# Ordering of the interleaved late modulation columns in the token stage: chunk loads, PSUM bank sharing and the final transpose

A Trainium2 kernel in raw Bass, reviewed for correctness before it was run.

## The reference

~~~python
import jax, jax.numpy as jnp
from jax import lax
import numpy as np
D_MODEL = 1024
BATCH = 1
SEQ = 128
DEPTH = 1
DEC_BATCH = 1
DEC_SEQ = 2048
PAST_LEN = 256
GRID_W = 64
CONV_W = 256
CONV_K = 3
RWKV_HEADS = 8
RWKV_HEAD = 64
RWKV_W = RWKV_HEADS * RWKV_HEAD
LORA_DECAY = 64
LORA_A = 64
LORA_GATE = 128
N_DIR = 2
GN_EPS = 64e-5
SGU_GROUPS = 4
SGU_W = 256
SGU_GROUP_W = SGU_W // SGU_GROUPS
CHUNK = 128
N_BRANCH = 3
IN_SIZES = (CONV_W, CONV_W, CONV_W,
            RWKV_W, RWKV_W, RWKV_W,
            N_DIR * LORA_DECAY, N_DIR * LORA_A, LORA_GATE,
            SGU_W, SGU_W,
            N_BRANCH * D_MODEL)
IN_OFFSETS = tuple(np.cumsum(IN_SIZES)[:-1].tolist())
IN_COLS = sum(IN_SIZES)
N_EXPERTS = 16
N_GROUPS = 4
GROUP_SIZE = N_EXPERTS // N_GROUPS
TOP_K = 2
D_EXPERT = 256
MOE_BLOCK = 128
NORM_EPS = 1e-6
N_MOD = 6
kernel_name = "hybrid_flow_conv_rwkv7_sgu_moe_step"
def _normal(k, shape, scale):
    return scale * jax.random.normal(k, shape, jnp.float32)
def rms_norm(x, g):
    x32 = x.astype(jnp.float32)
    y = x32 * lax.rsqrt(jnp.mean(x32 * x32, axis=-1, keepdims=True) + NORM_EPS)
    return (y * g.astype(jnp.float32)).astype(x.dtype)
def layer_norm(x, g, b):
    x32 = x.astype(jnp.float32)
    mu = jnp.mean(x32, axis=-1, keepdims=True)
    var = jnp.mean(jnp.square(x32 - mu), axis=-1, keepdims=True)
    y = (x32 - mu) * lax.rsqrt(var + NORM_EPS)
    return (y * g.astype(jnp.float32) + b.astype(jnp.float32)).astype(x.dtype)
def short_conv3(x, w, grid):
    rows, cols = grid
    B, T, C = x.shape
    xp = jnp.pad(x.reshape(B, rows, cols, C), ((0, 0), (0, 0), (1, 1), (0, 0)))
    y = w[0] * xp[:, :, :-2] + w[1] * xp[:, :, 1:-1] + w[2] * xp[:, :, 2:]
    return y.reshape(B, T, C)
def rwkv7_bidirectional(r, k, v, w_lo, a_lo, g_lo, s0, w0, w2, a0, a2, g2, k_k, k_a, r_k, lnx_w, lnx_b):
    f32 = jnp.float32
    B, T, C = r.shape
    H, N = RWKV_HEADS, RWKV_HEAD
    r, k, v = r.astype(f32), k.astype(f32), v.astype(f32)
    w_logit = w0.astype(f32) + jnp.einsum('btdr,drc->btdc', jnp.tanh(w_lo.astype(f32)), w2.astype(f32))
    decay = jnp.exp(-jnp.exp(-jax.nn.softplus(-w_logit) - 0.5))
    a = jax.nn.sigmoid(a0.astype(f32) + jnp.einsum('btdr,drc->btdc', a_lo.astype(f32), a2.astype(f32)))
    g = jax.nn.sigmoid(g_lo.astype(f32)) @ g2.astype(f32)
    kk = (k * k_k.astype(f32)).reshape(B, T, H, N)
    kk = (kk / jnp.maximum(jnp.sqrt(jnp.sum(kk * kk, axis=-1, keepdims=True)), 1e-12)).reshape(B, T, C)
    k_dir = k[:, :, None, :] * (1.0 + (a - 1.0) * k_a.astype(f32))
    kka = kk[:, :, None, :] * a
    def to_scan(t):
        fwd, bwd = (t, t) if t.ndim == 3 else (t[:, :, 0], t[:, :, 1])
        st = jnp.stack([fwd, jnp.flip(bwd, axis=1)], axis=2).reshape(B, T, N_DIR, H, N)
        return jnp.moveaxis(st, 1, 0)
    xs = (to_scan(r), to_scan(decay), to_scan(k_dir), to_scan(v), to_scan(kk), to_scan(kka))
    def step(S, inp):
        r_t, w_t, k_t, v_t, kk_t, kka_t = inp
        sa = jnp.einsum('bdhvk,bdhk->bdhv', S, kk_t)
        S = (S * w_t[..., None, :] - sa[..., :, None] * kka_t[..., None, :]
             + v_t[..., :, None] * k_t[..., None, :])
        return S, jnp.einsum('bdhvk,bdhk->bdhv', S, r_t)
    s_final, ys = lax.scan(step, s0.astype(f32), xs)
    ys = jnp.moveaxis(ys, 0, 1)
    y = ys[:, :, 0] + jnp.flip(ys[:, :, 1], axis=1)
    mu = jnp.mean(y, axis=-1, keepdims=True)
    var = jnp.mean(jnp.square(y - mu), axis=-1, keepdims=True)
    yn = ((y - mu) * lax.rsqrt(var + GN_EPS)).reshape(B, T, C) * lnx_w.astype(f32) + lnx_b.astype(f32)
    rk = (r[:, :, None, :] * k_dir * r_k.astype(f32).reshape(C)).reshape(B, T, N_DIR, H, N).sum(-1).sum(2)
    bonus = (rk[..., None] * v.reshape(B, T, H, N)).reshape(B, T, C)
    return (yn + bonus) * g, s_final
def spatial_gating(u, v, ln_g, ln_b, ws, bs):
    B, T, _ = v.shape
    vn = layer_norm(v, ln_g, ln_b).reshape(B, T // CHUNK, CHUNK, SGU_GROUPS, SGU_GROUP_W)
    mixed = jnp.einsum('gpq,bnqgc->bnpgc', ws, vn) + jnp.swapaxes(bs, 0, 1)[:, :, None]
    return u * mixed.reshape(B, T, SGU_W)
def parallel_mixer(h, s0, grid, lp):
    B, T, _ = h.shape
    z = h @ lp['w_in']
    cb, cc, cx, r, k, v, w_lo, a_lo, g_lo, su, sv, gates = jnp.split(z, IN_OFFSETS, axis=-1)
    y_conv = cb * short_conv3(cc * cx, lp['conv_w'], grid)
    y_rwkv, s_final = rwkv7_bidirectional(
        r, k, v, w_lo.reshape(B, T, N_DIR, LORA_DECAY), a_lo.reshape(B, T, N_DIR, LORA_A), g_lo, s0,
        lp['rwkv_w0'], lp['rwkv_w2'], lp['rwkv_a0'], lp['rwkv_a2'], lp['rwkv_g2'],
        lp['rwkv_k_k'], lp['rwkv_k_a'], lp['rwkv_r_k'], lp['rwkv_lnx_w'], lp['rwkv_lnx_b'])
    y_sgu = spatial_gating(su, sv, lp['sgu_ln_g'], lp['sgu_ln_b'], lp['sgu_ws'], lp['sgu_bs'])
    g_conv, g_rwkv, g_sgu = jnp.split(jax.nn.sigmoid(gates.astype(jnp.float32)).astype(h.dtype), N_BRANCH, axis=-1)
    merged = (g_conv * (y_conv @ lp['proj_conv'])
              + g_rwkv * (y_rwkv.astype(h.dtype) @ lp['proj_rwkv'])
              + g_sgu * (y_sgu @ lp['proj_sgu']))
    return merged @ lp['w_out'], s_final
def routed_moe(h, router_w, router_b, w1, w3, w2):
    B, T, D = h.shape
    hf = h.reshape(B * T, D)
    n_tok = B * T
    scores = jax.nn.sigmoid(hf.astype(jnp.float32) @ router_w.astype(jnp.float32))
    biased = (scores + router_b.astype(jnp.float32)).reshape(n_tok, N_GROUPS, GROUP_SIZE)
    group_score = lax.top_k(biased, TOP_K)[0].sum(-1)
    g_sel = jnp.argmax(group_score, axis=-1).astype(jnp.int32)
    in_group = jnp.take_along_axis(biased, g_sel[:, None, None], axis=1)[:, 0]
    local = lax.top_k(in_group, TOP_K)[1].astype(jnp.int32)
    expert_idx = g_sel[:, None] * GROUP_SIZE + local
    gate = jnp.take_along_axis(scores, expert_idx, axis=1)
    gate = (gate / jnp.sum(gate, axis=-1, keepdims=True)).astype(h.dtype)
    nk = n_tok * TOP_K
    flat_e = expert_idx.reshape(nk)
    order = jnp.argsort(flat_e).astype(jnp.int32)
    sorted_e = flat_e[order]
    counts = jnp.bincount(flat_e, length=N_EXPERTS).astype(jnp.int32)
    padded = (counts + MOE_BLOCK - 1) // MOE_BLOCK * MOE_BLOCK
    pad_end = jnp.cumsum(padded)
    pad_start = pad_end - padded
    start = jnp.cumsum(counts) - counts
    dest = (pad_start[sorted_e] + jnp.arange(nk, dtype=jnp.int32) - start[sorted_e]).astype(jnp.int32)
    n_blocks = -(-nk // MOE_BLOCK) + N_EXPERTS
    n_rows = n_blocks * MOE_BLOCK
    src_token = jnp.full((n_rows,), n_tok, jnp.int32).at[dest].set(order // TOP_K)
    block_expert = jnp.minimum(
        jnp.searchsorted(pad_end, jnp.arange(n_blocks, dtype=jnp.int32) * MOE_BLOCK, side='right'),
        N_EXPERTS - 1)
    x_rows = jnp.concatenate([hf, jnp.zeros((1, D), hf.dtype)], axis=0)[src_token]
    x_rows = x_rows.reshape(n_blocks, MOE_BLOCK, D)
    def block_ffn(args):
        xb, e = args
        return (jax.nn.silu(xb @ w1[e]) * (xb @ w3[e])) @ w2[e]
    y_rows = lax.map(block_ffn, (x_rows, block_expert)).reshape(n_rows, D)
    dest_of_assign = jnp.zeros((nk,), jnp.int32).at[order].set(dest)
    y = jnp.sum(y_rows[dest_of_assign].reshape(n_tok, TOP_K, D) * gate[..., None], axis=1)
    return y.reshape(B, T, D)
def trunk_layer(x, mod, s0, grid, lp, router_w, router_b):
    sh1, sc1, ga1, sh2, sc2, ga2 = jnp.split(mod[:, None, :], N_MOD, axis=-1)
    h = rms_norm(x, lp['norm1_g']) * (1 + sc1) + sh1
    mix, s_final = parallel_mixer(h, s0, grid, lp)
    x = x + ga1 * mix
    h = rms_norm(x, lp['norm2_g']) * (1 + sc2) + sh2
    x = x + ga2 * routed_moe(h, router_w, router_b, lp['exp_w1'], lp['exp_w3'], lp['exp_w2'])
    return x, s_final
def setup_inputs(seed: int = 0) -> dict:
    key = jax.random.key(seed)
    ks = iter(jax.random.split(key, 40))
    L, D, H, N = DEPTH, D_MODEL, RWKV_HEADS, RWKV_HEAD
    return {
        'x_prompt': _normal(next(ks), (BATCH, SEQ, D), 1.0),
        'x_sample': _normal(next(ks), (DEC_BATCH, DEC_SEQ, D), 1.0),
        'state_rwkv': _normal(next(ks), (DEC_BATCH, L, N_DIR, H, N, N), 0.5),
        'c': _normal(next(ks), (DEC_BATCH, D), 1.0),
        'c_ctx': _normal(next(ks), (D,), 1.0),
        'norm1_g': 1.0 + _normal(next(ks), (L, D), 0.02),
        'norm2_g': 1.0 + _normal(next(ks), (L, D), 0.02),
        'final_g': 1.0 + _normal(next(ks), (D,), 0.02),
        'ada_w': _normal(next(ks), (L, D, N_MOD * D), 0.5 * D ** -0.5),
        'ada_b': _normal(next(ks), (L, N_MOD * D), 0.02),
        'w_in': _normal(next(ks), (L, D, IN_COLS), D ** -0.5),
        'conv_w': _normal(next(ks), (L, CONV_K, CONV_W), CONV_K ** -0.5),
        'rwkv_w0': _normal(next(ks), (L, N_DIR, RWKV_W), 0.5),
        'rwkv_w2': _normal(next(ks), (L, N_DIR, LORA_DECAY, RWKV_W), 0.5 * LORA_DECAY ** -0.5),
        'rwkv_a0': _normal(next(ks), (L, N_DIR, RWKV_W), 0.1),
        'rwkv_a2': _normal(next(ks), (L, N_DIR, LORA_A, RWKV_W), 0.5 * LORA_A ** -0.5),
        'rwkv_g2': _normal(next(ks), (L, LORA_GATE, RWKV_W), LORA_GATE ** -0.5),
        'rwkv_k_k': 1.0 + _normal(next(ks), (L, RWKV_W), 0.1),
        'rwkv_k_a': 1.0 + _normal(next(ks), (L, RWKV_W), 0.1),
        'rwkv_r_k': _normal(next(ks), (L, H, N), 0.1),
        'rwkv_lnx_w': 1.0 + _normal(next(ks), (L, RWKV_W), 0.02),
        'rwkv_lnx_b': _normal(next(ks), (L, RWKV_W), 0.02),
        'sgu_ln_g': 1.0 + _normal(next(ks), (L, SGU_W), 0.02),
        'sgu_ln_b': _normal(next(ks), (L, SGU_W), 0.02),
        'sgu_ws': _normal(next(ks), (L, SGU_GROUPS, CHUNK, CHUNK), CHUNK ** -0.5),
        'sgu_bs': 1.0 + _normal(next(ks), (L, SGU_GROUPS, CHUNK), 0.1),
        'proj_conv': _normal(next(ks), (L, CONV_W, D), CONV_W ** -0.5),
        'proj_rwkv': _normal(next(ks), (L, RWKV_W, D), RWKV_W ** -0.5),
        'proj_sgu': _normal(next(ks), (L, SGU_W, D), SGU_W ** -0.5),
        'w_out': _normal(next(ks), (L, D, D), D ** -0.5),
        'router_w': _normal(next(ks), (D, N_EXPERTS), D ** -0.5),
        'router_b': _normal(next(ks), (N_EXPERTS,), 0.01),
        'exp_w1': _normal(next(ks), (L, N_EXPERTS, D, D_EXPERT), D ** -0.5),
        'exp_w3': _normal(next(ks), (L, N_EXPERTS, D, D_EXPERT), D ** -0.5),
        'exp_w2': _normal(next(ks), (L, N_EXPERTS, D_EXPERT, D), D_EXPERT ** -0.5),
    }
def reference(x_prompt, x_sample, state_rwkv, c, c_ctx, norm1_g, norm2_g, final_g, ada_w, ada_b, w_in,
              conv_w, rwkv_w0, rwkv_w2, rwkv_a0, rwkv_a2, rwkv_g2, rwkv_k_k, rwkv_k_a, rwkv_r_k,
              rwkv_lnx_w, rwkv_lnx_b, sgu_ln_g, sgu_ln_b, sgu_ws, sgu_bs, proj_conv, proj_rwkv, proj_sgu,
              w_out, router_w, router_b, exp_w1, exp_w3, exp_w2):
    ctx_grid = (1, x_prompt.shape[1])
    rows = x_sample.shape[1] // GRID_W
    lat_grid = (rows, GRID_W)
    x_ctx, x_lat = x_prompt, x_sample
    s_ctx0 = jnp.zeros((x_prompt.shape[0], N_DIR, RWKV_HEADS, RWKV_HEAD, RWKV_HEAD), jnp.float32)
    new_states = []
    for l in range(DEPTH):
        lp = {
            'norm1_g': norm1_g[l], 'norm2_g': norm2_g[l], 'w_in': w_in[l], 'conv_w': conv_w[l],
            'rwkv_w0': rwkv_w0[l], 'rwkv_w2': rwkv_w2[l], 'rwkv_a0': rwkv_a0[l], 'rwkv_a2': rwkv_a2[l],
            'rwkv_g2': rwkv_g2[l], 'rwkv_k_k': rwkv_k_k[l], 'rwkv_k_a': rwkv_k_a[l], 'rwkv_r_k': rwkv_r_k[l],
            'rwkv_lnx_w': rwkv_lnx_w[l], 'rwkv_lnx_b': rwkv_lnx_b[l],
            'sgu_ln_g': sgu_ln_g[l], 'sgu_ln_b': sgu_ln_b[l], 'sgu_ws': sgu_ws[l], 'sgu_bs': sgu_bs[l],
            'proj_conv': proj_conv[l], 'proj_rwkv': proj_rwkv[l], 'proj_sgu': proj_sgu[l], 'w_out': w_out[l],
            'exp_w1': exp_w1[l], 'exp_w3': exp_w3[l], 'exp_w2': exp_w2[l],
        }
        mod_ctx = (jax.nn.silu(c_ctx) @ ada_w[l] + ada_b[l])[None]
        mod_lat = jax.nn.silu(c) @ ada_w[l] + ada_b[l]
        x_ctx, s_ctx = trunk_layer(x_ctx, mod_ctx, s_ctx0, ctx_grid, lp, router_w, router_b)
        x_lat, _ = trunk_layer(x_lat, mod_lat, state_rwkv[:, l], lat_grid, lp, router_w, router_b)
        new_states.append(s_ctx)
    y_prompt = rms_norm(x_ctx, final_g)
    y_sample = rms_norm(x_lat, final_g)
    new_state_rwkv = jnp.stack(new_states, axis=1).astype(x_prompt.dtype)
    return (y_prompt, y_sample, new_state_rwkv)
_drawn_inputs = setup_inputs
def setup_inputs(seed=0):
    import zlib
    import numpy as np
    out = dict(_drawn_inputs(seed))
    spreads = {}
    factors = {'state_rwkv': 8.0,
     'final_g': 8.3,
     'rwkv_k_k': 15.721,
     'rwkv_lnx_w': 32.901,
     'rwkv_lnx_b': 37.729,
     'sgu_ln_g': 21.577,
     'sgu_ln_b': 18.395,
     'norm2_g': 4.069,
     'sgu_bs': 3.933}
    for name, (base, spread) in spreads.items():
        noise = np.random.default_rng([zlib.crc32(name.encode()), seed]).standard_normal(out[name].shape)
        drawn = base * np.exp(spread * noise) if base else spread * noise
        out[name] = __import__('jax').numpy.asarray(drawn.astype(out[name].dtype))
    for name, factor in factors.items():
        out[name] = (out[name] * factor).astype(out[name].dtype)
    return out
~~~

## The kernel before

This version failed with a data race:

~~~text
PsumBankConflict: PSUM bank conflict (core 0): PE WRITE(a_ps) and the earlier Activation READ(a_ps) both use PSUM bank 2, partitions 0-31, and nothing orders them: the earlier instruction is Activation instruction #11 and engine PE is only synchronized with Activation instructions through #8. Two engines may not access one 2048-byte PSUM bank within the same 32-partition quadrant at the same time, reads included and whether or not their bytes overlap (here partitions 0-127 on Activation and 0-127 on PE): the bank is one single-ported RAM per partition and the hardware does not arbitrate. On trn2 the NEFF runs to completion and NRT reports TRAINIUM_NC_ERROR_TYPE_PSUM_COLLISION (NRT_EXEC_COMPLETED_WITH_ERR, code 1004), a colliding read can return corrupted data and a colliding Activation or DVE write is mostly dropped; measured for every pairing of a PE write, an Activation read or write and a DVE read or write in one block, clean across quadrants and across banks. Order the two with a semaphore wait, or put them on different banks. (neuron-cc's scheduler fences such pairs, in a pass concourse does not run; Tile serializes the accesses to each PSUM bank.)
Prior Instruction I-416 : ACT Activation out=[dt.float32@a_glo_set:[[128, 128], [1, 128]]] in=[dt.float32@a_ps_set+1280:[[4096, 128], [1, 128]], 0, 1, 0] func=ActivationFunctionType.Sigmoid  update:S[a_lo_ok]++1
[cut]
~~~

Parts that the change does not touch are left out, as marked.

~~~python
from contextlib import ExitStack
import numpy as np
import concourse.bass as bass
from concourse import mybir
F32 = mybir.dt.float32
U32, I32 = mybir.dt.uint32, mybir.dt.int32
ALU = mybir.AluOpType
ACT = mybir.ActivationFunctionType
X_AXIS = mybir.AxisListType.X
P = 128
D = 1024
KD = D // P
NT = 17
LAT = 16
H, N = 8, 64
W = H * N
NEXP = 16
FE = 256
EPS = 1e-6
GN_EPS = 64e-5
DECAY = float(np.exp(-0.5))
CB, CC, CX = 0, 256, 512
CR, CK, CV = 768, 1280, 1792
CWLO, CALO, CGLO, CSU, CSV, CGATE = 2304, 2432, 2560, 2688, 2944, 3200
IDENT, LOW, UP, LOWI, UPI = range(5)
CUMI = (5, 6)
IND = 7
ONE = P - 1
START = 8
NCONST = 12
SB = 32
HR = SB // 2
NB = (NT * P * 2 + NEXP * (P - 1)) // P
ROUTE_COLS = 20 + NT + NB + NEXP * NEXP + NT
ROUTE_OH = 24
WSLOTS = 4
EARLY = 3
# ... lines 38 to 67 left out
def over_tiles(e, step):
    for t in range(2):
        step(t, t, 0, 3)
    with e.Fori(1, LAT // 2 - 1) as j:
        step(j * 2, 0, j, 3)
        step(j * 2 + 1, 1, j, 3)
    for t in range(LAT - 2, NT):
        step(t, t % 2, t // 2, LAT - t)
class Sems:
    def __init__(self, nc, ctx):
        self.nc, self.taken = nc, []
        ctx.callback(self.clear)
    def __call__(self, name):
        self.taken.append(self.nc.alloc_semaphore(name=name))
# ... lines 82 to 85 left out
def stage_tokens(nc, io, scr, K):
    with ExitStack() as ctx:
        def sb(name, shape):
            return ctx.enter_context(nc.sbuf_tensor(name, shape, F32))
        sem = Sems(nc, ctx)
        ps = ctx.enter_context(nc.psum_tensor("a_ps", [P, 8, 512], F32))
# ... lines 92 to 102 left out
        X = [sb(f"a_x{b}", [P, D]) for b in range(2)]
# ... lines 104 to 111 left out
        WLO, ALO, GLO = sb("a_wlo", [P, P]), sb("a_alo", [P, P]), sb("a_glo", [P, P])
# ... lines 113 to 115 left out
        CBSU = sb("a_cbsu", [P, 4, P])
# ... lines 117 to 119 left out
        SV = sb("a_sv", [P, 256])
# ... lines 121 to 141 left out
        part = sb("a_part", [P, 4, P])
        ones = sb("a_ones", [P, 2])
        modT = sb("a_modT", [P, 2, 32])
        late_b, late_m, late, ind = (aw[0:64, i, :] for i in range(4))
        B_T, B_F1, B_F2, B_F3, B5, B6, B7 = 0, 2, 3, 4, 5, 6, 7
        s = {n: sem("a_" + n) for n in (
            "prm_in", "ssx_ok", "ms_ok", "xrt_ok", "rc_ok", "xm_ok", "xn_ok", "hT_ps", "hT_ok",
            "F1", "F2", "F3", "lo_ok", "cc_ok", "cbsu_ok", "pc_ok", "yc_ok", "conv_ok",
            "K", "R", "V", "SV", "WL0", "AL0", "WL1", "AL1", "G", "MIX",
            "k_ok", "r_ok", "v_ok", "sv_ok", "kk0_ok", "ksq_ok", "n2_ok", "st_ok", "mv_ok", "var_ok", "sq_ok",
            "sqm_ok", "kk_ok", "vn_ok", "vg_ok", "vb_ok", "m1_ok", "tw0", "ta0", "tw1", "ta1",
            "sg0", "sg1", "ag0", "ag1", "ka0", "ka1", "am0", "am1", "kd0", "kd1",
            "s1", "s2", "s3", "rk_ok", "bm_ok", "bonus_ok", "g_ok", "mix_ok", "sgu_ok",
            "stA", "stD0", "stD1", "stO", "stC",
            "ident_in", "c_in", "rows_in", "cT", "rowsT", "sig_ok", "sil_ok", "ada_ps", "pt_ok", "mod_ok", "gs_ok",
            "ones_ok", "aw_in", "acc_ok", "part_ok", "late_ps", "late_T", "late_in", "turn_ps", "late_b", "late_ok", "stL")}
        ada_in = [sem(f"a_ada_in{i}") for i in range(2)]
        GROUPS = {"F1": ((CWLO, CSU),), "K": ((CK, CV),), "SV": ((CSV, CGATE),), "F2": ((CC, CR),),
                  "F3": ((CB, CC), (CSU, CSV)), "R": ((CR, CK),), "V": ((CV, CWLO),)}
        win_in = {name: sem("a_win_in_" + name) for name in GROUPS}
        x_in = [sem(f"a_x_in{b}") for b in range(2)]
        st_h = [sem(f"a_st_h{b}") for b in range(2)]
        def tile_of(ap, t):
            return ap[bass.ds(t, 1)].rearrange("a p n -> (a p) n")
        with nc.Block() as block:
            @block.sync
            def _(sp):
                def load_x(t, b):
                    sp.dma_start(X[b][:, :], tile_of(io["x_all"], t)).then_inc(x_in[b], 16)
                ada = io["ada_w"].rearrange("(k p) n -> p k n", p=P)
                w_v = io["w_in"].rearrange("(k p) n -> p k n", p=P)
                def load_ada(n):
                    sp.dma_start(cw[n % 2], ada[:, :, n * 512:(n + 1) * 512]).then_inc(ada_in[n % 2], 16)
                def load_group(name):
                    for lo, hi in GROUPS[name]:
                        sp.dma_start(win[:, :, lo:hi], w_v[:, :, lo:hi]).then_inc(win_in[name], 16)
                def load_late(c):
                    at = 2 * D + c * P
                    sp.dma_start(aw[:, :, :], ada[:, :, bass.ds(at, P)]).then_inc(s["aw_in"], 16)
                sp.dma_start(K["ident"][:, :], io["consts"][:, IDENT, :]).then_inc(s["ident_in"], 16)
                sp.dma_start(crow, io["c_all"].rearrange("v (k p) -> (v k) p", p=P)).then_inc(s["c_in"], 16)
                sp.dma_start(prow[0:16, :], io["ada_b"][0:2 * D].rearrange("(k p) -> k p", p=P)).then_inc(s["rows_in"], 16)
                sp.dma_start(prow[16:24, :], io["norm1_g"].rearrange("(k p) -> k p", p=P)).then_inc(s["rows_in"], 16)
                sp.dma_start(prow[24:30, :], io["conv_w"].rearrange("c (k p) -> (c k) p", p=P)).then_inc(s["rows_in"], 16)
                load_x(0, 0)
                load_ada(0)
                load_ada(1)
                load_group("F1")
                for n in (2, 3):
                    sp.wait_ge(s["ada_ps"], n - 1)
                    load_ada(n)
                load_group("K")
                load_x(1, 1)
                loads = [(lw[:, :], io["rwkv_w2"]), (la[:, :], io["rwkv_a2"]), (lg[:, :], io["rwkv_g2"]),
                         (prm[:, 0, :], io["rwkv_w0"][0].partition_broadcast(P)),
                         (prm[:, 1, :], io["rwkv_w0"][1].partition_broadcast(P)),
                         (prm[:, 2, :], io["rwkv_a0"][0].partition_broadcast(P)),
                         (prm[:, 3, :], io["rwkv_a0"][1].partition_broadcast(P)),
                         (prm[:, 4, :], io["rwkv_k_k"].partition_broadcast(P)),
                         (prm[:, 5, :], io["rwkv_k_a"].partition_broadcast(P)),
                         (prm[:, 6, :], io["rwkv_r_k"].partition_broadcast(P)),
                         (lng[:, :], io["sgu_ln_g"].partition_broadcast(P)),
                         (lnb[:, :], io["sgu_ln_b"].partition_broadcast(P)),
                         (lxb[:, :], io["rwkv_lnx_b"].partition_broadcast(P)),
                         (wsT[:, :, :], io["sgu_wsT"])]
                for g in range(4):
                    loads.append((bsb[64 * (g % 2):64 * (g % 2) + 64, g // 2, :],
                                  io["sgu_bs"][g].partition_broadcast(64)))
                for name in ("SV", "F2"):
                    load_group(name)
                for dst, src in loads:
                    sp.dma_start(dst, src).then_inc(s["prm_in"], 16)
                for name in ("F3", "R", "V"):
                    load_group(name)
                load_late(0)
                def step(t, b, n, left):
                    last = left == 0
                    if left >= 2:
                        after(sp, s["xn_ok"], t)
                        load_x(t + 2, b)
                    if left > 0:
                        sp.wait_ge(s["ident_in"], 16)
                        after(sp, s["part_ok"], t, 2)
                        load_late(t * 2 + 1)
                    else:
                        sp.wait_ge(s["late_b"], 1)
                        sp.dma_start(ind, io["consts"][0:64, IND, :]).then_inc(s["late_in"], 16)
                        for v in range(2):
                            sp.dma_start(late_b[32 * v:32 * v + 32, :], io["ada_b"][2 * D:].rearrange("(k p) -> k p", p=P))\
                                .then_inc(s["late_in"], 16)
                            sp.dma_start(late_m[32 * v + 16:32 * v + 24, :], io["norm2_g"].rearrange("(k p) -> k p", p=P))\
                                .then_inc(s["late_in"], 16)
                    sp.wait_ge(s["ident_in"], 16)
                    after(sp, s["hT_ok"], t, 2)
                    sp.dma_start(tile_of(scr["h"], t), hT[b][:, :, :].rearrange("p k n -> p (k n)"))\
                        .then_inc(st_h[b], 16)
                    after(sp, s["conv_ok"], t)
                    after(sp, s["sgu_ok"], t)
                    sp.dma_start(tile_of(scr["cs"], t), oC[:, :, :].rearrange("p k n -> p (k n)")).then_inc(s["stC"], 16)
                    if left > 1:
                        sp.wait_ge(s["ident_in"], 16)
                        sp.wait_ge(s["part_ok"], t * 4 + 4)
                        load_late(t * 2 + 2)
                    sp.wait_ge(s["ident_in"], 16)
                    after(sp, s["r_ok"], t)
                    after(sp, s["v_ok"], t)
                    after(sp, s["kk_ok"], t)
                    sp.dma_start(tile_of(scr["A"], t), oA[:, :, :].rearrange("p k n -> p (k n)")).then_inc(s["stA"], 16)
                    for d in range(2):
                        after(sp, s[f"sg{d}"], t)
                        after(sp, s[f"ka{d}"], t)
                        after(sp, s[f"kd{d}"], t)
                        sp.dma_start(tile_of(scr[f"D{d}"], t), oD[d][:, :, :].rearrange("p k n -> p (k n)"))\
                            .then_inc(s[f"stD{d}"], 16)
                    after(sp, s["g_ok"], t)
                    after(sp, s["bonus_ok"], t)
                    sp.dma_start(tile_of(scr["O"], t), oO[:, :, :].rearrange("p k n -> p (k n)")).then_inc(s["stO"], 16)
                over_tiles(sp, step)
                sp.wait_ge(s["late_ok"], 1)
                sp.dma_start(scr["late"], late).then_inc(s["stL"], 16)
                sp.wait_ge(s["stL"], 16)
                for name in ("stC", "stA", "stD0", "stD1", "stO"):
                    sp.wait_ge(s[name], 16 * NT)
                sp.wait_ge(st_h[0], 16 * 9)
                sp.wait_ge(st_h[1], 16 * 8)
            @block.scalar
            def _(act):
                def sum_squares(t, b, n):
                    after(act, x_in[b], n, 16)
                    freed(act, s["hT_ps"], t)
                    nc.scalar.activation(junk[:, :], X[b][:, :], ACT.Square, accum_out=ssx[:, :])\
                        .then_inc(s["ssx_ok"], 1)
                def evacuate_h(t, b, v):
                    after(act, s["hT_ps"], t)
                    for k in range(4):
                        ins = nc.scalar.activation(hT[b][:, k, :], ps[:, B_T, k * P:(k + 1) * P], ACT.Identity,
                                                   bias=K["pt"][:, v * 48 + k:v * 48 + k + 1],
                                                   scale=K["gs"][:, 0, v, k:k + 1])
                    ins.then_inc(s["hT_ok"], 1)
                act.wait_ge(s["cT"], 1)
                nc.scalar.activation(sig[:, :], ps[:, B5, 0:16], ACT.Sigmoid).then_inc(s["sig_ok"], 1)
                sum_squares(0, 0, 0)
                act.wait_ge(s["ms_ok"], 1)
                nc.scalar.activation(sqs[:, 9:10], sqi[:, 9:10], ACT.Sqrt).then_inc(s["xrt_ok"], 1)
                act.wait_ge(s["gs_ok"], 2)
                evacuate_h(0, 0, 0)
                def step(t, b, n, left):
                    last = left == 0
                    if not last:
                        sum_squares(t + 1, 1 - b, n + b)
                    after(act, s["F1"], t)
                    nc.scalar.activation(WLO[:, :], ps[:, B_F1, 0:P], ACT.Tanh)
                    nc.scalar.activation(ALO[:, :], ps[:, B_F1, P:2 * P], ACT.Copy)
                    nc.scalar.activation(GLO[:, :], ps[:, B_F1, 2 * P:3 * P], ACT.Sigmoid).then_inc(s["lo_ok"], 1)
                    after(act, s["F2"], t)
                    freed(act, s["pc_ok"], t)
                    nc.scalar.activation(CCs[:, :, :].rearrange("p a n -> p (a n)"), ps[:, B_F2, 0:256], ACT.Copy)\
                        .then_inc(s["cc_ok"], 1)
                    after(act, s["F3"], t)
                    freed(act, s["conv_ok"], t)
                    freed(act, s["sgu_ok"], t)
                    nc.scalar.activation(CBSU[:, :, :].rearrange("p a n -> p (a n)"), ps[:, B_F3, :], ACT.Copy)\
                        .then_inc(s["cbsu_ok"], 1)
                    after(act, s["K"], t)
                    freed(act, s["kd1"], t)
# ... lines 307 to 335 left out
            def _(dve):
# ... lines 337 to 347 left out
                def late_part(c, i, at):
# ... lines 349 to 351 left out
                    for k in range(KD):
                        for v in range(2):
# ... lines 354 to 356 left out
                            else:
                                dve.wait_ge(s["acc_ok"], at * 14 + 2 * (k - 1) + v + 1)
                                ins = nc.vector.scalar_tensor_tensor(own, aw[:, k, :], sil[:, 8 * v + k:8 * v + k + 1], own,
                                                                     ALU.mult, ALU.add)
                            ins.then_inc(s["acc_ok"] if k < KD - 1 else s["part_ok"], 1)
                nc.vector.memset(ones[:, :], 1.0).then_inc(s["ones_ok"], 1)
                dve.wait_ge(s["sig_ok"], 1)
# ... lines 364 to 387 left out
                def step(t, b, n, left):
# ... lines 389 to 393 left out
                    else:
                        dve.wait_ge(s["part_ok"], 4 * LAT)
                        nc.vector.memset(late_m, 1.0).then_inc(s["late_b"], 1)
                    after(dve, s["cc_ok"], t)
# ... lines 398 to 440 left out
                    if not last:
                        after(dve, s["late_ps"], t)
                        nc.vector.tensor_copy(modT[:, :, bass.ds(t * 2, 2)],
                                              ps[:, B_F1, 384:388].rearrange("p (c v) -> p v c", v=2)).then_inc(s["late_T"], 1)
                    after(dve, s["V"], t)
                    freed(dve, s["stA"], t, 16)
# ... lines 447 to 498 left out
                pool.wait_ge(s["prm_in"], 16 * 18)
                def step(t, b, n, left):
                    last = left == 0
                    g = nc.gpsimd
                    after(pool, s["k_ok"], t)
                    freed(pool, s["kk_ok"], t)
                    g.tensor_tensor(kk0[:, :], Ks[:, :], prm[:, kkb, :], ALU.mult).then_inc(s["kk0_ok"], 1)
                    freed(pool, s["am1"], t)
                    g.tensor_tensor(m1[:, :], Ks[:, :], prm[:, kab, :], ALU.mult).then_inc(s["m1_ok"], 1)
                    after(pool, s["cbsu_ok"], t)
                    pool.wait_ge(s["yc_ok"], t * 6 + 6)
                    freed(pool, s["stC"], t, 16)
                    g.tensor_tensor(oC[:, 0:2, :], CBSU[:, 0:2, :], Yc[:, :, :], ALU.mult).then_inc(s["conv_ok"], 1)
                    after(pool, s["vn_ok"], t)
                    g.tensor_tensor(vg[:, :], vn[:, :], lng[:, :], ALU.mult).then_inc(s["vg_ok"], 1)
                    after(pool, s["vg_ok"], t)
                    freed(pool, s["MIX"], t)
                    g.tensor_tensor(vb[:, :], vg[:, :], lnb[:, :], ALU.add).then_inc(s["vb_ok"], 1)
                    after(pool, s["kk_ok"], t)
                    for d in range(2):
                        after(pool, s[f"ag{d}"], t)
                        freed(pool, s[f"stD{d}"], t, 16)
                        g.tensor_tensor(oD[d][:, 1, :], oA[:, 1, :], ag[d][:, :], ALU.mult).then_inc(s[f"ka{d}"], 1)
                        after(pool, s[f"am{d}"], t)
                        g.tensor_tensor(oD[d][:, 0, :], am[:, :], Ks[:, :], ALU.add).then_inc(s[f"kd{d}"], 1)
                    after(pool, s["kd1"], t)
                    freed(pool, s["rk_ok"], t)
                    g.tensor_tensor(rsum[:, :], oD[0][:, 0, :], oD[1][:, 0, :], ALU.add).then_inc(s["s1"], 1)
                    after(pool, s["s1"], t)
                    after(pool, s["r_ok"], t)
                    g.tensor_tensor(rsum[:, :], rsum[:, :], oA[:, 0, :], ALU.mult).then_inc(s["s2"], 1)
                    after(pool, s["s2"], t)
                    g.tensor_tensor(rsum[:, :], rsum[:, :], prm[:, rkb, :], ALU.mult).then_inc(s["s3"], 1)
                    after(pool, s["rk_ok"], t)
                    after(pool, s["v_ok"], t)
                    freed(pool, s["stO"], t, 16)
                    g.tensor_tensor(oO[:, 0, :].rearrange("p (h n) -> p h n", h=H),
                                    oA[:, 2, :].rearrange("p (h n) -> p h n", h=H),
                                    rk8[:, :].unsqueeze(2).broadcast_to([P, H, N]), ALU.mult).then_inc(s["bm_ok"], 1)
                    after(pool, s["bm_ok"], t)
                    g.tensor_tensor(oO[:, 0, :], oO[:, 0, :], lxb[:, :], ALU.add).then_inc(s["bonus_ok"], 1)
                    after(pool, s["mix_ok"], t)
                    g.tensor_tensor(oC[:, 2:4, :], CBSU[:, 2:4, :], mixs[:, :, :], ALU.mult).then_inc(s["sgu_ok"], 1)
                over_tiles(pool, step)
            @block.tensor
            def _(pe):
                def transposes(t):
                    after(pe, s["xn_ok"], t)
                    freed(pe, s["hT_ok"], t, 2)
                    for k in range(KD):
                        ins = nc.tensor.transpose(ps[:, B_T + k // 4, (k % 4) * P:(k % 4 + 1) * P],
                                                  Xn[:, k * P:(k + 1) * P], ident)
                    ins.then_inc(s["hT_ps"], 1)
                def by_feature(bank, cols, b):
                    for j, c in enumerate(cols):
                        for k in range(KD):
                            ins = nc.tensor.matmul(ps[:, bank, j * P:(j + 1) * P], win[:, k, c:c + P], hT[b][:, k, :],
                                                   start=k == 0, stop=k == KD - 1)
                    return ins
                def by_token(bank, c, width, b):
                    for k in range(KD):
                        ins = nc.tensor.matmul(ps[:, bank, 0:width], hT[b][:, k, :], win[:, k, c:c + width],
                                               start=k == 0, stop=k == KD - 1)
                    return ins
                pe.wait_ge(s["ident_in"], 16)
                pe.wait_ge(s["c_in"], 16)
                nc.tensor.transpose(ps[:, B5, 0:16], crow, K["ident"][0:16, 0:16]).then_inc(s["cT"], 1)
                pe.wait_ge(s["rows_in"], 48)
                nc.tensor.transpose(ps[:, B6, 0:30], prow, K["ident"][0:30, 0:30]).then_inc(s["rowsT"], 1)
                transposes(0)
                pe.wait_ge(s["sil_ok"], 1)
                both = sil[:, :].rearrange("p (v k) -> p k v", v=2)
                for n in range(4):
                    pe.wait_ge(ada_in[n % 2], 16 * (n // 2 + 1))
                    for j in range(4):
                        a = 2 * (4 * n + j)
                        for k in range(KD):
                            ins = nc.tensor.matmul(ps[:, B7, a:a + 2], cw[n % 2][:, k, j * P:(j + 1) * P], both[:, k, :],
                                                   start=k == 0, stop=k == KD - 1)
                    ins.then_inc(s["ada_ps"], 1)
                def late_sums(t):
                    pe.wait_ge(s["part_ok"], t * 4 + 4)
                    freed(pe, s["late_T"], t)
                    for i in range(4):
                        ins = nc.tensor.matmul(ps[:, B_F1, 384 + i:385 + i], part[:, i, :], ones[:, 0:1], start=True, stop=True)
                    ins.then_inc(s["late_ps"], 1)
                def step(t, b, n, left):
                    last = left == 0
                    def weights(name):
                        if isinstance(t, int) and t == 0:
                            pe.wait_ge(win_in[name], 16 * len(GROUPS[name]))
                    after(pe, s["hT_ok"], t, 2)
                    freed(pe, s["lo_ok"], t)
                    weights("F1")
                    by_feature(B_F1, (CWLO, CALO, CGLO), b).then_inc(s["F1"], 1)
                    freed(pe, s["mix_ok"], t)
                    weights("K")
                    by_token(B5, CK, W, b).then_inc(s["K"], 1)
                    freed(pe, s["ta1"], t)
                    weights("SV")
                    by_token(B6, CSV, 256, b).then_inc(s["SV"], 1)
                    freed(pe, s["pc_ok"], t)
                    weights("F2")
                    by_feature(B_F2, (CC, CC + P, CX, CX + P), b).then_inc(s["F2"], 1)
                    freed(pe, s["cbsu_ok"], t)
                    weights("F3")
                    by_feature(B_F3, (CB, CB + P, CSU, CSU + P), b).then_inc(s["F3"], 1)
                    if not last:
                        late_sums(t)
                    else:
                        pe.wait_ge(s["late_T"], LAT)
                        nc.tensor.transpose(ps[0:64, B_F1, 384:512], modT[:, :, :].rearrange("p v c -> p (v c)"), ident)\
                            .then_inc(s["turn_ps"], 1)
                    freed(pe, s["g_ok"], t)
                    weights("R")
                    by_token(B7, CR, W, b).then_inc(s["R"], 1)
                    after(pe, s["k_ok"], t)
                    weights("V")
                    by_token(B5, CV, W, b).then_inc(s["V"], 1)
                    if isinstance(t, int) and t == 0:
                        pe.wait_ge(s["prm_in"], 16 * 18)
                    after(pe, s["lo_ok"], t)
                    after(pe, s["sv_ok"], t)
                    nc.tensor.matmul(ps[:, B6, :], WLO[0:64, :], lw[0:64, :], start=True, stop=True).then_inc(s["WL0"], 1)
                    after(pe, s["r_ok"], t)
                    nc.tensor.matmul(ps[:, B7, :], ALO[0:64, :], la[0:64, :], start=True, stop=True).then_inc(s["AL0"], 1)
                    if not last:
                        transposes(t + 1)
                    after(pe, s["v_ok"], t)
                    nc.tensor.matmul(ps[:, B5, :], WLO[64:128, :], lw[64:128, :], start=True, stop=True)\
                        .then_inc(s["WL1"], 1)
                    after(pe, s["tw0"], t)
                    nc.tensor.matmul(ps[:, B6, :], ALO[64:128, :], la[64:128, :], start=True, stop=True)\
                        .then_inc(s["AL1"], 1)
                    after(pe, s["ta0"], t)
                    nc.tensor.matmul(ps[:, B7, :], GLO[:, :], lg[:, :], start=True, stop=True).then_inc(s["G"], 1)
                    after(pe, s["vb_ok"], t)
                    after(pe, s["tw1"], t)
                    for g in range(4):
                        q = 64 * (g % 2)
                        ins = nc.tensor.matmul(ps[q:q + 64, B5, (g // 2) * P:(g // 2 + 1) * P],
                                               vb[:, g * 64:(g + 1) * 64], wsT[:, g, :], start=True, stop=True)
                    ins.then_inc(s["MIX"], 1)
                over_tiles(pe, step)
def stage_scan(nc, io, scr, K):
    with ExitStack() as ctx:
        def sb(name, shape):
            return ctx.enter_context(nc.sbuf_tensor(name, shape, F32))
        def each(name, shape):
            return [sb(f"b_{name}{d}", shape) for d in range(2)]
        def each2(name, shape):
            return [[sb(f"b_{name}{d}{b}", shape) for b in range(2)] for d in range(2)]
        sem = Sems(nc, ctx)
        ps = ctx.enter_context(nc.psum_tensor("b_ps", [P, 8, 512], F32))
        const = sb("b_const", [P, NCONST, P])
        ident = K["ident"][:, :]
        F = each("f", [P, 5, W])
        FR, FKK, FKD, FKA, FSG = range(5)
        V = each2("v", [P, W])
        EI, EN, EX = each("ei", [P, W]), each("en", [P, W]), each("ex", [P, W])
        PM, fac = each2("pm", [P, 4, 2]), each("fac", [P, 4])
        Qt, Rt = each("q", [P, W]), each("r", [P, W])
        Bt, Kt = each2("b", [P, W]), each2("k", [P, W])
        QT = each2("qT", [P, 4, P])
        RT, BT, KT = each("rT", [P, 4, P]), each("bT", [P, 4, P]), each("kT", [P, 4, P])
        Ar, AT = each("ar", [P, H, P]), sb("b_at", [P, H, P])
        AL5, AL6 = each("al5", [P, H, P]), each("al6", [P, H, P])
        ArbT, AqkT, ArkT = (each(n, [P, H, P]) for n in ("arbT", "aqkT", "arkT"))
        TZ, TI, TIT, U = (each(n, [P, H, P]) for n in ("tz", "ti", "tiT", "u"))
        Xs, Us, Yo = each("xs", [P, W]), each("us", [P, W]), each("yo", [P, W])
        Shd, SN = each("shd", [P, 4, P]), each("sn", [P, 4, N])
        TA, TT, tmp = sb("b_ta", [P, SB, SB]), sb("b_tt", [P, HR, SB]), sb("b_tmp", [P, HR * HR])
        def per_dir(name, n=2):
            return [sem(f"b_{name}{d}") for d in range(n)]
        def per_group(name):
            return [[sem(f"b_{name}{d}{g}") for g in range(2)] for d in range(2)]
        const_in, s0_in, s_out, clear_ok = sem("b_const_in"), sem("b_s0_in"), sem("b_s_out"), sem("b_clear_ok")
        f_in = per_dir("f_in")
        v_in = per_group("v_in")
        cum_ps, e_ok, x_ok, kx_ok = per_dir("cum_ps"), per_dir("e_ok"), per_dir("x_ok"), per_dir("kx_ok")
        pm_ps, pm_ok, fac_ok = per_dir("pm_ps"), per_dir("pm_ok"), per_dir("fac_ok")
        q_ok, r_ok, b_ok, k_ok = per_dir("q_ok"), per_dir("r_ok"), per_dir("b_ok"), per_dir("k_ok")
        qT_ps, rT_ps, bT_ps, kT_ps = per_dir("qT_ps"), per_dir("rT_ps"), per_dir("bT_ps"), per_dir("kT_ps")
        qT_ok, rT_ok, bT_ok, kT_ok = per_dir("qT_ok"), per_dir("rT_ok"), per_dir("bT_ok"), per_dir("kT_ok")
        a_ps, ar_ok = per_group("a_ps"), per_group("ar_ok")
        arb_ps, aqk_ps, ark_ps = per_group("arb_ps"), per_group("aqk_ps"), per_group("ark_ps")
        arb_ok, aqk_ok, ark_ok = per_group("arb_ok"), per_group("aqk_ok"), per_group("ark_ok")
        at_ok = sem("b_at_ok")
        a_st, ta_in, tt0_ok, tm_ok, ts_ok, tt_st = (sem("b_" + n) for n in (
            "a_st", "ta_in", "tt0_ok", "tm_ok", "ts_ok", "tt_st"))
        tz_in = per_dir("tz_in")
        al5_ok, al6_ok = per_dir("al5_ok"), per_dir("al6_ok")
        turn_ok, u5_ps, u5_ok, w5_ps, tr5_ok = (per_group(n) for n in ("turn_ok", "u5_ps", "u5_ok", "w5_ps", "tr5_ok"))
# ... lines 692 to 695 left out
        GROUPS = [(d, g) for g in range(2) for d in range(2)]
        PAIRS = [((0, 0), (1, 1)), ((1, 0), (0, 1))]
        NS = SB - 1
        LO, HI = [slice(0, 64), slice(64, P)], [slice(64, P), slice(0, 64)]
# ... lines 700 to 703 left out
        def tile_at(d, q):
            if isinstance(q, int) and q == LAT:
                return LAT
            return q if d == 0 else 15 - q
        def heads(g):
# ... lines 709 to 719 left out
        with nc.Block() as block:
            @block.sync
            def _(sp):
# ... lines 723 to 774 left out
                def step(q, b, n, left):
                    first = isinstance(q, int) and q == 0
                    one = [tile_at(d, q + 1 if left > 1 else LAT) for d in range(2)]
                    two = [tile_at(d, q + 2 if left > 2 else LAT) for d in range(2)]
                    past = [q - 1, 16 - q]
                    if left > 2 and not isinstance(q, int):
# ... lines 781 to 801 left out
                for d in range(2):
                    after(sp, y_ok[d], LAT)
                    sp.dma_start(tile_of(scr[f"Y{d}"], LAT), Yo[d][:, :]).then_inc(y_st[d], 16)
                    sp.wait_ge(s_ok[d], 1)
                    sp.dma_start(io["state_new"][d], SN[d][:, :, :]).then_inc(s_out, 16)
# ... lines 807 to 1240 left out
def stage_merge(nc, io, scr, K):
    with ExitStack() as ctx:
        def sb(name, shape):
            return ctx.enter_context(nc.sbuf_tensor(name, shape, F32))
        sem = Sems(nc, ctx)
        ps = ctx.enter_context(nc.psum_tensor("c_ps", [P, 8, 512], F32))
# ... lines 1247 to 1250 left out
        RCOLS = 4 * NEXP
# ... lines 1252 to 1268 left out
        GB, PB, WB, TB = (0, 1, 2), (3, 4), (5, 6), 7
        HB = (TB, WB[0])
# ... lines 1271 to 1278 left out
        def tiles(e, step):
            step(0, 0, 0, 3)
            with e.Fori(0, LAT // 2 - 1) as j:
                step(j * 2 + 1, 1, j, 3)
                step(j * 2 + 2, 0, j + 1, 3)
            step(LAT - 1, 1, LAT // 2 - 1, 1)
            step(LAT, 0, LAT // 2, 0)
        def first(t):
            return isinstance(t, int) and t == 0
# ... lines 1288 to 1572 left out
def stage_route(nc, io, scr, K):
    with ExitStack() as ctx:
        def sb(name, shape, dt=F32):
            return ctx.enter_context(nc.sbuf_tensor(name, shape, dt))
        sem = Sems(nc, ctx)
        ps = ctx.enter_context(nc.psum_tensor("r_ps", [P, 3, 512], F32))
        BIG = 1e30
        E, G, M = NEXP, 4, 4
# ... lines 1581 to 1721 left out
def stage_experts(nc, io, scr, K):
    with ExitStack() as ctx:
        def sb(name, shape):
            return ctx.enter_context(nc.sbuf_tensor(name, shape, F32))
        sem = Sems(nc, ctx)
        ps = ctx.enter_context(nc.psum_tensor("e_ps", [P, 8, 512], F32))
        ident = K["ident"][:, :]
        S = 4
        wu, wd = K["wu"], K["wd"]
        X = [sb(f"e_x{i}", [P, D]) for i in range(S)]
# ... lines 1732 to 1743 left out
        TB, UB, AB, YB = (0, 1), (2, 3), 4, (5, 6)
# ... lines 1745 to 1886 left out
def stage_combine(nc, io, scr, K):
    with ExitStack() as ctx:
        def sb(name, shape):
            return ctx.enter_context(nc.sbuf_tensor(name, shape, F32))
# ... lines 1891 to 1992 left out
def program(nc, io, scr):
    with ExitStack() as ctx:
        K = {"logits": ctx.enter_context(nc.sbuf_tensor("logits", [P, NT * NEXP], F32)),
             "ident": ctx.enter_context(nc.sbuf_tensor("ident", [P, P], F32)),
             "pt": ctx.enter_context(nc.sbuf_tensor("pt", [P, 118], F32)),
             "gs": ctx.enter_context(nc.sbuf_tensor("gs", [P, 2, 2, KD], F32))}
# ... lines 1999 to 2001 left out
        K["dest"] = ctx.enter_context(nc.sbuf_tensor("dest", [P, 2, NT], U32))
        K["src"] = ctx.enter_context(nc.sbuf_tensor("src", [P, NB], U32))
        K["gate"] = ctx.enter_context(nc.sbuf_tensor("gate", [P, 2, NT], F32))
        K["plan"] = ctx.enter_context(nc.sbuf_tensor("plan", [1, 3, NB], I32))
        K["x2"] = ctx.enter_context(nc.sbuf_tensor("x2_all", [P, NT, D], F32))
        K["fg"] = ctx.enter_context(nc.sbuf_tensor("final_rows", [P, D], F32))
        with ExitStack() as weights:
            K["wu"] = weights.enter_context(nc.sbuf_tensor("expert_up", [P, WSLOTS, KD, 2 * FE], F32))
            K["wd"] = weights.enter_context(nc.sbuf_tensor("expert_down", [P, WSLOTS, 2, D], F32))
# ... lines 2011 to 2013 left out
SCRATCH = {"late": (2 * 4 * KD, P), "h": (NT, P, D), "cs": (NT, P, 4 * P), "A": (NT, P, 3 * W), "D0": (NT, P, 3 * W),
# ... lines 2015 to 2017 left out
NAMES = ["s_" + n for n in SCRATCH] + ["state_new", "y_all"]
def kernel(**inputs):
# ... lines 2020 to 2042 left out
    for n, v in a.items():
        arrays["in_" + n] = _np.ascontiguousarray(v)
        io[n] = nc.dram_tensor("in_" + n, v.shape, _mybir.dt.float32, kind="ExternalInput").ap()
    scr = {n: nc.dram_tensor("s_" + n, shape, _mybir.dt.float32, kind="Internal").ap() for n, shape in SCRATCH.items()}
    for n, shape in (("y_all", (NT, P, D)), ("state_new", (2, P, 4, N))):
        io[n] = nc.dram_tensor(n, shape, _mybir.dt.float32, kind="ExternalOutput").ap()
# ... lines 2049 to 2051 left out
    state = r["state_new"].reshape(2, 2, N, 4, N).transpose(0, 3, 1, 4, 2).reshape(1, 1, 2, H, N, N)
    return y[None, LAT * P:].copy(), y[None, :LAT * P].copy(), _np.ascontiguousarray(state)
~~~

## The change

The token stage computes the last four sixths of the adaLN projection in the shadow of the tile loop. Each tile loads two 128-column chunks of `ada_w`, VectorE forms per-partition partial products, and TensorE sums them over partitions into spare columns of the F1 bank. The change orders those column sums behind ScalarE's reads of the bank, and orders the next tile's F1 matmuls behind VectorE's copy of the sums. It also makes the load of the second chunk wait for the exact count that marks the first chunk as consumed.

~~~diff
--- before.py
+++ after.py
@@ -220,9 +220,9 @@
                         after(sp, s["xn_ok"], t)
                         load_x(t + 2, b)
                     if left > 0:
                         sp.wait_ge(s["ident_in"], 16)
-                        after(sp, s["part_ok"], t, 2)
+                        sp.wait_ge(s["part_ok"], t * 4 + 2)
                         load_late(t * 2 + 1)
                     else:
                         sp.wait_ge(s["late_b"], 1)
                         sp.dma_start(ind, io["consts"][0:64, IND, :]).then_inc(s["late_in"], 16)
@@ -577,9 +577,9 @@
                                                    start=k == 0, stop=k == KD - 1)
                     ins.then_inc(s["ada_ps"], 1)
                 def late_sums(t):
                     pe.wait_ge(s["part_ok"], t * 4 + 4)
-                    freed(pe, s["late_T"], t)
+                    after(pe, s["lo_ok"], t)
                     for i in range(4):
                         ins = nc.tensor.matmul(ps[:, B_F1, 384 + i:385 + i], part[:, i, :], ones[:, 0:1], start=True, stop=True)
                     ins.then_inc(s["late_ps"], 1)
                 def step(t, b, n, left):
@@ -588,8 +588,9 @@
                         if isinstance(t, int) and t == 0:
                             pe.wait_ge(win_in[name], 16 * len(GROUPS[name]))
                     after(pe, s["hT_ok"], t, 2)
                     freed(pe, s["lo_ok"], t)
+                    freed(pe, s["late_T"], t)
                     weights("F1")
                     by_feature(B_F1, (CWLO, CALO, CGLO), b).then_inc(s["F1"], 1)
                     freed(pe, s["mix_ok"], t)
                     weights("K")
@@ -605,9 +606,9 @@
                     by_feature(B_F3, (CB, CB + P, CSU, CSU + P), b).then_inc(s["F3"], 1)
                     if not last:
                         late_sums(t)
                     else:
-                        pe.wait_ge(s["late_T"], LAT)
+                        after(pe, s["lo_ok"], t)
                         nc.tensor.transpose(ps[0:64, B_F1, 384:512], modT[:, :, :].rearrange("p v c -> p (v c)"), ident)\
                             .then_inc(s["turn_ps"], 1)
                     freed(pe, s["g_ok"], t)
                     weights("R")
~~~

## The check

The check is the build for the chip, then a run in the instruction-level simulator with its race detector on. The run must end, and the outputs must be finite and agree with the reference within bounds. The ways it can end:

A. it passes
B. a data race: two accesses to the same memory (SBUF, PSUM or DRAM) that nothing orders, a PSUM bank conflict among them
C. a semaphore race: a wait that different increments can meet, or an increment or clear that is not ordered with a wait and can change what the wait sees
D. deadlock or hang: instructions wait on each other for ever, whether the build finds the cycle, the simulator stops, or the run times out
E. NaN or inf turns up in an output or on the way
F. wrong values: finite, but they differ from the reference by more than the check allows
G. a read of memory that was never written or still holds another tile's data, or an access out of bounds
H. the build refuses the kernel: no space, an operand or instruction that the hardware rules do not allow, or a check of the builder such as low-precision accumulation
I. the chip stops the program with an error

## The review, before the run

The helper bodies are cut. From their uses, `after(e, s, t, n)` waits for (t+1)·n and `freed` waits for t·n. The review assumes that.

**PSUM bank 2 (`B_F1`), the reported conflict.** Per tile t the accesses are:
- PE writes F1 in columns 0:384.
- ACT reads them three times; the last read increments `lo_ok`.
- PE writes columns 384:388 in `late_sums`.
- DVE copies them to `modT` and increments `late_T`.

Each hand-over now has a wait:
- ACT read to PE sums: `after(pe, s["lo_ok"], t)`, that is `lo_ok` ≥ t+1.
- PE sums to DVE: `after(dve, s["late_ps"], t)`. DVE therefore also follows ACT's reads through PE, so no ACT/DVE read pair is left open.
- DVE copy to the next F1: `freed(pe, s["late_T"], t)` before `by_feature(B_F1, ...)`.
- F1 to ACT: `after(act, s["F1"], t)`.

The PSUM page's bank-by-quadrant rule, reads included, is met on this bank.

**Last tile, t = 16.** The explicit `late_T` ≥ LAT wait is gone from the transpose. The new `freed` at the head of the step waits for 16, and `late_T` receives exactly 16 increments (t = 0..15). `modT` is thus complete before it is transposed. `after(pe, s["lo_ok"], 16)` covers ACT's reads. PE does not write the bank again in this stage.

**`aw` and `part_ok`.** One `late_part` gives 14 `acc_ok` and 2 `part_ok`, so a tile gives 4 `part_ok`.
- Chunk 2t+1 may overwrite `aw` once the count is 4t+2, which is now the wait. The old value 2t+2 was already met for every t ≥ 1, because 4t ≥ 2t+2, so that overwrite was unordered.
- Chunk 2t+2 waits for 4t+4.
- Loads run c = 0..31, ending at column 2048+31·128+128 = 6144, the width of `ada_w`.
- With one load in flight at a time, `aw_in` cannot be met by a mixture of two DMAs.

**`part` and `ones`.** PE reads them after `part_ok` ≥ 4t+4. DVE rewrites `part` in tile t+1, after it has waited for `late_ps` of tile t. The memset of `ones` precedes every `part_ok` on DVE.

**Deadlock.**
- `lo_ok`(t) needs F1(t) and `sum_squares(t+1)`. The latter needs x tile t+1, loaded in SP step t−1 or in the prologue. Neither depends on later PE work of tile t.
- `late_T`(t−1) precedes DVE's wait for V(t−1) and needs nothing from PE step t.
- SP's wait for 4t+2 needs chunk 2t, issued in SP step t−1 after `sgu_ok`(t−1). DVE appears to compute chunk 2t at the head of its step t, before it needs chunk 2t+1. No cycle is visible.

**Reuse of `aw` at the end.** DVE waits for `part_ok` ≥ 64, does the memset of `late_m` and signals `late_b`. Only then does SP load `ind`, `late_b` and the `norm2_g` rows. `late` is stored after `late_ok`, and `stL` is awaited.

**Layout.** Sum column i = 2c+v matches `"p (c v) -> p v c"`. The transpose gives row 32v+c, which matches the two `ada_b` halves and the `norm2_g` rows at 32v+16. Each column sum is a closed group with start and stop set, and no F1 group is open at that time. The arithmetic stays fp32.

**Least trust.** The cut DVE code deserves the least: the exact position of the two `late_part` calls, the combination of turned sums with `late_b`, `ind` and `late_m`, and the merge stage that reads `scr["late"]`. The earlier run stopped at tile 0, so it exercised none of the last-tile path. A missed wait there would be a race; a wrong `ind` column would give wrong values.

Chances: A 64%, B 12%, F 9%, D 6%, C 3%, E 2%, G 2%, H 1%, I 1%.

Forecast: A

## The result

The version passed the check. It also gave the right result on a Trainium2 chip.

## Why

Three runs bear on this. The version before stopped with a PSUM bank conflict, and the version after passed the simulator and gave the right result on a chip. The helper bodies are cut. The passing run agrees with reading `after(e, s, t, n)` as a wait for (t+1)·n and `freed` as a wait for t·n.

**ScalarE reads against the column sums.** The report names the Sigmoid that increments `a_lo_ok` as Activation instruction #11.
- Count the ScalarE instructions from one: the Sigmoid into `sig`, a Square, a Sqrt, four from `evacuate_h`, the Square for tile 1, then Tanh, Copy and Sigmoid. Number 11 is the `GLO` read of tile 0.
- The PE instruction is cut from the report. After tile 0's F1, the next PE write to bank 2 is `late_sums(0)`. The F1 after that already waited on `lo_ok`.
- The old `late_sums` waited on `part_ok` and `late_T`, and neither covers that read.
- The new line `after(pe, s["lo_ok"], t)` asks for t+1, and the last of the three reads supplies it.
- Columns 384:388 do not overlap columns 0:384, but that does not help. The report says that two engines may not use one bank and quadrant together, reads included.

**VectorE copy against the next F1.** VectorE reads the sums and increments `late_T`. `freed(pe, s["late_T"], t)` now stands before `by_feature(B_F1, ...)`, the first write of the bank in a step. In its old place it came after F1 and guarded only the sums. Whether another chain, such as `hT_ok`, already ordered F1 behind the copy lies in cut code, so the need for the move is not settled.

**The last tile.** The transpose lost `pe.wait_ge(s["late_T"], LAT)`. `late_T` receives 16 increments, for t = 0 to 15, and at t = 16 the `freed` at the head of the step asks for 16. TensorE takes its waits in program order, so `modT` is still complete. The new `after(pe, s["lo_ok"], t)` orders the transpose behind the last ScalarE reads. Without it, the same conflict would be expected here (not run).

**The buffer `aw`.** A tile adds four to `part_ok`, two per chunk.
- At t = 1 the first chunk is consumed at count 6. The old `after(sp, s["part_ok"], t, 2)` asked for 4, which tile 0 had already supplied.
- `load_late(3)` could then have been issued while chunk 2 was still being loaded or read.
- At t = 0 both forms ask for 2, so the fault begins at tile 1. The run before stopped on a tile 0 access and reported nothing about it. That fault is read from the counts and was not run alone.
- The new `t * 4 + 2` gives 2, 6, 10 and so on. With `part_ok` at `t * 4 + 4` for the other load, each overwrite waits for both partial products of the chunk before it.

**Deadlock.** The new early wait on `lo_ok` follows F1 in TensorE's order. On ScalarE, `sum_squares(t+1)` precedes the reads and needs `hT_ps` ≥ t+1, which step t−1 or the prologue supplied, and an x tile loaded earlier. Nothing there waits for later TensorE work of step t.

**Accumulation.** Each column sum opens and closes in one matmul, after the F1 groups have closed. The Trainium skill, page "PSUM — Partial Sum Buffer", states that opening a group clears status bits over the bank and not data, so the F1 values are not altered.

The evidence does not show which of the edits are needed singly. Only the missing `lo_ok` order before the column sums was reported by a run; the one before the last-tile transpose is read from the code.

## On a chip

This version gave the right result on a Trainium2 chip, so the pass carried over here. In general, the Trainium skill's page "PSUM — Partial Sum Buffer" says that colliding reads near the edge of the overlap can return wrong data even without the error being raised. One good chip run is therefore weaker evidence of order than the waits in the code and the simulator's race detector.

## The review in hindsight

The forecast of A was right. The step that decided it was listing every access to bank 2 in one tile and giving each hand-over its own wait: "Each hand-over now has a wait". The second was working out the `part_ok` counts: "The old value 2t+2 was already met for every t ≥ 1". This showed that the change also repaired a fault the earlier run had not reached. The last-tile count, 16 increments against a wait for 16, closed the removal of the explicit `late_T` wait.

One gap is real but harmless. The deadlock paragraph says that `lo_ok`(t) "needs F1(t) and `sum_squares(t+1)`" and then names only the x tile. It leaves out `freed(act, s["hT_ps"], t)` inside `sum_squares`. That wait asks for t+1, which the transposes of step t−1 or the prologue have given, so the conclusion stands. "The earlier run stopped at tile 0" was stated without the count of ScalarE instructions that supports it.

## What to carry to other kernels

When spare columns of a PSUM bank are lent to a second job, list every engine that touches the bank in a trip and put a wait on each hand-over, because disjoint columns do not make two engines safe. Put the wait that frees the bank before the first write of the trip, not before the write that happens to use the lent columns. Compare each wait value with the increments per trip at trip 1 as well as trip 0: 2t+2 and 4t+2 agree at zero and part from there. A run that stops at its first conflict says nothing of the faults behind it.
